# A change to a kernel

A Trainium2 kernel in raw Bass. Each change is traced through the code before it is run; then its result is given, and at the end why.

## The inputs

From the reference program:

~~~python
D_MODEL = 1024
BATCH = 1
SEQ = 512
DEPTH = 2
N_A_LAYERS = DEPTH // 2
N_B_LAYERS = DEPTH - N_A_LAYERS
D_FF = 2816
RMS_EPS = 1e-6
RWKV_HEAD = 64
RWKV_HEADS = D_MODEL // RWKV_HEAD
DECAY_LORA = 64
AAA_LORA = 64
GATE_LORA = 128
GN_EPS = 64e-5
ATT_HEAD = 64
Q_HEADS = D_MODEL // ATT_HEAD
KV_HEADS = 4
GROUP = Q_HEADS // KV_HEADS
WINDOW = 128
BLOCK = 128
KV_WIDTH = KV_HEADS * ATT_HEAD
MASK_VALUE = -1e30
DEPTH_2 = 1
SB_HEADS = 8
SB_HEAD_DIM = 64
SB_WIDTH = SB_HEADS * SB_HEAD_DIM
MLA_HEADS = 8
MLA_NOPE_DIM = 64
MLA_ROPE_DIM = 32
MLA_V_DIM = 64
MLA_Q_RANK = 384
MLA_KV_RANK = 256
MLA_WIDTH = MLA_HEADS * MLA_V_DIM
MLA_QK_DIM = MLA_NOPE_DIM + MLA_ROPE_DIM
Q_BLOCK = 128
ROPE_BASE = 10000.0
EPS = 1e-6
SPLITS = (SB_WIDTH, SB_WIDTH, SB_WIDTH, SB_WIDTH,
          MLA_Q_RANK, MLA_KV_RANK, MLA_ROPE_DIM, MLA_WIDTH,
          D_MODEL, D_MODEL)
IN_WIDTH = int(sum(SPLITS))
SPLIT_POINTS = tuple(int(v) for v in np.cumsum(SPLITS)[:-1])
def setup_inputs(seed=0):
    out = dict(first_inputs(seed))
    for name, value in second_inputs(seed + 1).items():
        if name != "x":
            out[name + "_2"] = value
    return out
def setup_inputs(seed=0):
    import zlib
    import numpy as np
    out = dict(_drawn_inputs(seed))
    spreads = {}
    factors = {'rwkv_w1': 8.0,
     'rwkv_w2': 8.0,
     'attn_b_q': 5.999,
     'attn_sinks': 3.903,
     'b_ada_2': 8.0,
     'norm_gain_2': 8.0,
     'q_norm_gain_2': 8.0,
     'w_uq_2': 8.0,
     'kv_norm_gain_2': 8.0,
     'w_ukv_2': 4.923,
     'w_branch_b_2': 4.798,
     'final_norm_gain_2': 2.786}
    for name, (base, spread) in spreads.items():
        noise = np.random.default_rng([zlib.crc32(name.encode()), seed]).standard_normal(out[name].shape)
        drawn = base * np.exp(spread * noise) if base else spread * noise
        out[name] = __import__('jax').numpy.asarray(drawn.astype(out[name].dtype))
    for name, factor in factors.items():
        out[name] = (out[name] * factor).astype(out[name].dtype)
    return out
~~~

## The kernel

This version passes the check below. Parts that the changes do not touch are left out, as marked.

~~~python
from contextlib import ExitStack
import numpy as np
import concourse.bass as bass
from concourse import mybir
ALU = mybir.AluOpType
ACT = mybir.ActivationFunctionType
F32 = mybir.dt.float32
F32R = mybir.dt.float32r
P = 128
T = 512
D = 1024
KT = D // P
FF = 2816
FT = FF // P
UC = 512
RS = 4
RW = 4
TT = T // P
EPS = 1e-6
CH = 64
CHUNKS = T // CH
HEADS = D // 64
KV = 256
# ... lines 24 to 30 left out
FB = FF * 2 // UC
SETB, SETA = 1, 0
# ... lines 33 to 35 left out
def ffn_units(w_in, w_out):
    half = UC // 2
    gate, up = w_in[:, :FF].reshape(D, FB, half), w_in[:, FF:].reshape(D, FB, half)
    first = np.concatenate([gate, up], 2).reshape(D, FB * UC)
# ... lines 40 to 43 left out
        self.at, self.parts, self.n = {}, [], 0
    def add(self, name, tiles):
        self.at[name] = self.n
# ... lines 47 to 67 left out
VEC = vector_table()
def rwkv_units(w1, a1, g1, w_rkv, w2, a2, g2, w_o):
    inner = np.concatenate([w1, a1, g1, w1, a1, g1], 1)
    outer = np.zeros((2, P, D), np.float32)
    outer[0, 0:64], outer[1, 64:P] = w2, a2
    return [in_units(inner), in_units(w_rkv[1]), in_units(outer[0]), in_units(outer[1]), in_units(w_rkv[0]),
            in_units(w_rkv[2]), in_units(g2), in_units(w_o)]
# ... lines 75 to 81 stand in the diff
    return table
def heads_tables():
    head = np.arange(D) // 64
    spread = (head[None, :] == np.arange(HEADS)[:, None]).astype(np.float32).reshape(HEADS, KT, P)
    rows, columns = np.zeros((P, KT, P), np.float32), np.zeros((P, KT, 32), np.float32)
    for g in range(4):
        rows[32 * g:32 * g + HEADS] = spread
    columns[:, :, 0:HEADS] = spread.transpose(2, 1, 0)
    return columns, rows
def program(nc, xT, weights, vectors, masks_in, gather_in, spread_in, rows_in, window_in, ada_in, pos_in, rope_in, fold_in,
            tri_in, mask_a_in, mask_b_in, out):
    n_units = weights.shape[0]
    with ExitStack() as ctx:
        place = [-(-nc.sbuf_base // 64) * 64]
        def sb(name, shape, dt=F32, at=None):
            size = int(np.prod(shape[1:])) * 4
            size = -(-size // 64) * 64
            offset = place[0] if at is None else at
            if at is None:
                place[0] += size
            assert offset + size <= nc.sbuf_usable_end, (name, offset + size)
            t = nc.alloc_sbuf_tensor_at(name, shape, dt, offset=offset)
            where[name] = offset
            return t
        where = {}
# ... lines 107 to 114 left out
        ident = sb("ident", [P, P])
        ones = sb("ones", [P, P])
        eps = sb("eps", [P, 1])
        sq = sb("sq", [P, 2, T])
# ... lines 119 to 121 left out
        diag = sb("diag", [P, TT, P])
        rstd = sb("rstd", [P, T])
# ... lines 124 to 126 left out
        mid_hi = sb("mid_hi", [P, FT, T], F32R)
        mid_lo = sb("mid_lo", [P, FT, T], F32R)
        place[0] += 64
        masks = sb("masks", [P, 10, CH])
        rows = sb("rows", [P, KV + 16])
# ... lines 132 to 169 left out
        def unit_products(pe, outs, hi, lo, first, last, n, i=None, per=0):
# ... lines 171 to 180 left out
        class Steps:
            def __init__(self, name, labels):
                self.sem, self.at, self.told = sem(name), {l if isinstance(l, tuple) else (l,): j + 1 for j, l in enumerate(labels)}, 0
                assert len(self.at) == len(labels), name
            def __call__(self, *label, i=None, k=0, m=1):
                return self.sem, count(self.at[label] + k * len(self.at), i, m * len(self.at))
            def tell(self, *label):
                self.told = self.told % len(self.at) + 1
                assert self.at[label] == self.told, (label, self.told)
                return self.sem, 1
# ... lines 191 to 211 left out
        def square(act, nm, j, src, **bias):
# ... lines 213 to 215 left out
            act.activation(sq[:, j % 2, :], src, ACT.Square, **bias).then_inc(sq_ready, 1)
        def add_square(dve, nm, j):
            if j in nm.summed:
                return
            first = all(i in nm.summed for i in range(j))
# ... lines 221 to 356 left out
        def input_parts_scalar(act, s, updates):
            for k in range(KT):
# ... lines 359 to 362 left out
                gain = "kv_norm" if s.kv is not None else s.gain_in
                act.activation(x_hi[:, k, :], h[:, k, :], ACT.Copy, scale=vcol(gain, k)).then_inc(x_hi_ready, 1)
                square(act, s.pre, k, h[:, k, :])
            if s.kv is not None:
                for k in range(KT):
                    act.wait_ge(w_used, s.kv + k + 1)
                    act.activation(x_hi[:, k, :], h[:, k, :], ACT.Copy, scale=vcol(s.gain_in, k)).then_inc(x_hi_ready, 1)
# ... lines 370 to 391 left out
        def ffn_scalar(act, s):
            norm_root(act, s.pre, bank[s.pre_at][0], D)
            act.wait_ge(wide_ready, s.pre.index + 1)
            act.activation(rstd[:], bank[s.pre_at][1][:], ACT.Copy).then_inc(rstd_ready, 1)
            def block(b, i=None):
# ... lines 397 to 399 left out
                for p in range(2):
# ... lines 401 to 403 left out
                    act.activation(o, u_buf[:, p, :], ACT.Copy).then_inc(mid_hi_ready, 1)
# ... lines 405 to 409 left out
        def ffn_vector(dve, s):
# ... lines 411 to 413 left out
            def block(b, set_, i=None):
                dve.wait_ge(w_used, count(s.u0 + (b + 1) * KT, i, 2 * KT))
                dve.wait_ge(rstd_ready, s.rs + 1)
                for p in range(2):
                    dve.tensor_tensor(g_buf[:, p, :], bank[set_][p][:], rstd[:], ALU.mult).then_inc(bank_read, 1)
                for p in range(2):
                    if b:
                        dve.wait_ge(mid_lo_ready, count(s.mid0 + 2 * b + p - 1, i, 4))
                    dve.tensor_tensor(u_buf[:, p, :], bank[set_][2 + p][:], rstd[:], ALU.mult).then_inc(bank_read, 1)
# ... lines 423 to 426 left out
                for p in range(2):
                    dve.wait_ge(mid_hi_ready, count(s.mid0 + 2 * b + p + 1, i, 4))
                    tile = slice(2 * b + p, 2 * b + p + 1) if i is None else bass.ds(i * 4 + (2 * b + p), 1)
                    lo, hi = (x[:, tile, :].rearrange("p a t -> p (a t)") for x in (mid_lo, mid_hi))
# ... lines 431 to 436 left out
            output_vector(dve, s)
        def update_f(dve, s, k):
            if k == 0:
                dve.wait_ge(wide_ready, s.post.index + 1)
                dve.wait_ge(f_ready, s.h0 + KT)
            dve.tensor_tensor(f[:, k, :], f[:, k, :], bank[s.post_at][1][:], ALU.mult).then_inc(tmp_ready, 1)
        def update_h(dve, s, k):
            dve.wait_ge(tmp_ready, s.h0 + k + 1)
            dve.tensor_tensor(h[:, k, :], h[:, k, :], f[:, k, :], ALU.add).then_inc(h_ready, 1)
        r_arr = sb("r_arr", [P, KT, T], at=where["mid_hi"])
        k_arr = sb("k_arr", [P, KT, T], at=where["r_arr"] + 4 * KT * T)
        v_arr = sb("v_arr", [P, TT, D], at=where["k_arr"] + 4 * KT * T)
        s_arr = sb("s_arr", [P, KT, T], at=where["v_arr"] + 4 * KT * T)
        u_arr = sb("u_arr", [P, KT, T + 1], at=where["s_arr"] + 4 * KT * T)
        tg_hi = sb("tg_hi", [P, T], F32R, at=where["u_arr"] + 16448)
        tg_lo = sb("tg_lo", [P, T], F32R, at=where["tg_hi"] + 4 * T)
        assert where["tg_lo"] + 4 * T <= where["mid_hi"] + 2 * 4 * FT * T
        a_arr = sb("a_arr", [P, KT, T], at=where["f"])
        wa_hi = sb("wa_hi", [P, T], F32R)
        wa_lo = sb("wa_lo", [P, T], F32R)
        reset = sb("reset", [P, T])
        omu = sb("omu", [P, 7 * KT])
        head_a = sb("head_a", [P, T])
        head_b = sb("head_b", [P, T], at=where["rstd"])
        head_c = sb("head_c", [HEADS, T], at=where["diag"])
# ... lines 462 to 465 left out
        wa_raw, tg_raw = v_arr[:, 0, 0:T], v_arr[:, 1, 0:T]
        u_hi = sb("u_hi", [P, KT, T + 1], F32R, at=where["r_arr"])
        u_lo = sb("u_lo", [P, KT, T + 1], F32R, at=where["v_arr"])
# ... lines 469 to 476 left out
        def chunks(t):
            return t.rearrange("p (c t) -> p c t", t=CH)
        def middle(t):
            return chunks(t[:])[:, :, CH // 2 - 1:CH // 2]
        grown = [sb(f"grown{j}", [P, T], at=where["u_arr"] + 12288 + 4 * T * j) for j in range(2)]
        def square_of(k):
            return v_arr[:, k, 0:T] if k < 4 else v_arr[:, k - 4, T:]
        def grown_of(k):
            return v_arr[:, k if k < 4 else k % 2, T:] if k < 6 else grown[k - 6][:]
        at_ = [where["x_hi"]]
        def pair_buffer(name, shape):
            t = sb(name, shape, at=at_[0])
            at_[0] += 4 * int(np.prod(shape[1:]))
            assert at_[0] <= where["x_hi"] + 2 * 4 * KT * T
            return t
        def core_buffer(name, shape, home, shift=0):
            return sb(name, shape, at=where[home] + shift)
        invs = [core_buffer(f"inv{p}", [P, 2, 8, CH], "u_arr", 4096 * p) for p in range(2)]
        mixed_a, solved, turned = (core_buffer(n, [P, 2, 8, P], "x_hi", 8192 * (j + 1)) for j, n in enumerate(("mixed_a", "solved", "turned")))
# ... lines 496 to 506 stand in the diff
                self.n_lora = first_unit
                self.n_k = first_unit + KT
                self.n_lora2 = self.n_k + 2 * KT
                self.n_r = self.n_lora2 + 4
                self.n_v = self.n_r + 2 * KT
                self.n_g = self.n_v + 2 * KT
                self.u1 = self.n_g + 2
                self.rows = KT
# ... lines 515 to 530 left out
        rv = Steps("rwkv_dve", ["zero", "reset", "reset0", "gn_eps"] + [("u_lo", k) for k in each] + ["wa_lo", "tg_lo"] +
                   [(n, 0) for n in PREP[:3]] + ["max", "rec"] + [(n, 0) for n in PREP[3:]] + [(n, k) for k in (1, 2) for n in PREP] + [("R", k) for k in range(3)] + [(n, k) for k in range(3, KT) for n in PREP + ["R"]])
# ... lines 533 to 540 left out
        def rwkv_tensor(pe, s):
# ... lines 542 to 545 left out
            for k in each:
# ... lines 547 to 549 left out
                for back in two:
                    t = slice(1 - back, T + 1 - back)
                    for j in two:
                        c = slice((2 * back + j) * P, (2 * back + j + 1) * P)
                        first, last = k == 0 and back == 0, k == KT - 1 and back == 1
# ... lines 555 to 566 left out
            pe.wait_ge(*rv("wa_lo"))
# ... lines 568 to 623 left out
        def rwkv_scalar(act, s):
# ... lines 625 to 629 left out
            for k in each:
                act.wait_ge(u_ready, k + 1)
                act.activation(u_hi[:, k, :], u_arr[:, k, :], ACT.Copy).then_inc(*ra.tell("u_hi", k))
            def mix(q):
# ... lines 634 to 637 left out
                act.activation(sq[:, q % 2, :], u_arr[:, k, 0:T], ACT.Copy, scale=vcol(f"mu{i}", k)).then_inc(mix_ready, 1)
            def tile(q):
# ... lines 640 to 644 left out
                act.activation(x_hi[:, q % KT, :], sq[:, q % 2, :], ACT.Copy).then_inc(x_hi_ready, 1)
# ... lines 646 to 650 left out
            act.activation(wa_raw[64:P, :], bank[SETB][0][64:P, :], ACT.Copy).then_inc(*ra.tell("a_in"))
# ... lines 652 to 680 left out
            def factors(k):
# ... lines 682 to 684 left out
                act.activation(t_gate[:], a_arr[:, k, :], ACT.Identity, scale=vcol("k_a", k), bias=omu[:, 6 * KT + k:6 * KT + k + 1]).then_inc(*ra.tell("gate", k))
                act.wait_ge(*rv("cm", k))
                if k:
                    act.wait_ge(*rv("A", k - 1))
                if k >= 4:
                    act.wait_ge(*rv("R", k - 4 if k < 6 else k - 2))
# ... lines 691 to 695 left out
            def r_out(b):
                act.wait_ge(w_used, s.n_r + (b + 1) * KT)
                for m in range(4):
                    act.activation(r_arr[:, 4 * b + m, :], all_banks[R_BANKS[b][m]][:], ACT.Copy).then_inc(*ra.tell("r", 4 * b + m))
            def v_out(b):
                act.wait_ge(w_used, s.n_v + (b + 1) * KT)
                if b:
                    act.wait_ge(*rv("R", 5))
                for t in range(TT):
                    act.activation(v_arr[:, t, b * T:(b + 1) * T], all_banks[V_BANKS[b][t]][:], ACT.Copy).then_inc(*ra.tell("v", b, t))
# ... lines 706 to 721 left out
        def rwkv_vector(dve, s):
# ... lines 723 to 726 left out
            dve.memset(reset[:].rearrange("p (c t) -> p c t", t=CH)[:, :, 0:1], 0.0).then_inc(*rv.tell("reset0"))
# ... lines 728 to 739 left out
            def mixing(q):
# ... lines 741 to 743 left out
                dve.scalar_tensor_tensor(out=sq[:, q % 2, :], in0=u_arr[:, k, 1:T + 1], scalar=omu[:, i * KT + k:i * KT + k + 1],
                                         in1=sq[:, q % 2, :], op0=ALU.mult, op1=ALU.add).then_inc(mixed, 1)
# ... lines 746 to 756 left out
            dve.tensor_tensor(wa_lo[:], wa_raw, wa_hi[:].bitcast(F32), ALU.subtract).then_inc(*rv.tell("wa_lo"))
            dve.tensor_tensor(tg_lo[:], tg_raw, tg_hi[:].bitcast(F32), ALU.subtract).then_inc(*rv.tell("tg_lo"))
            for q in range(KT, 2 * KT):
                tile(q)
            def prepare(k):
# ... lines 762 to 764 left out
                dve.tensor_tensor_scan(t_cum[:], reset[:], s_arr[:, k, :], 0.0, ALU.mult, ALU.add).then_inc(*rv.tell("cum", k))
                dve.wait_ge(*rv("cum", k))
                dve.tensor_tensor(chunks(t_mid[:]), chunks(t_cum[:]), middle(t_cum).to_broadcast([P, CHUNKS, CH]), ALU.subtract).then_inc(*rv.tell("cm", k))
                dve.wait_ge(*rv("cm", k))
                dve.tensor_tensor(fac_log[:, k, 0:CHUNKS - 1], chunks(t_mid[:])[:, 0:CHUNKS - 1, CH - 1],
                                  chunks(t_cum[:])[:, 1:CHUNKS, CH // 2 - 1], ALU.add).then_inc(*rv.tell("fl", k))
# ... lines 771 to 776 left out
                if k:
                    dve.wait_ge(*rv("A", k - 1))
# ... lines 779 to 781 left out
                dve.tensor_tensor(k_arr[:, k, :], t_gate[:], k_arr[:, k, :], ALU.mult).then_inc(*rv.tell("k2", k))
                dve.wait_ge(*rv("kk", k))
                dve.tensor_tensor(a_arr[:, k, :], t_kk[:], a_arr[:, k, :], ALU.mult).then_inc(*rv.tell("b", k))
                dve.wait_ge(*ra("E0", k))
                dve.wait_ge(*rv("b", k))
                dve.tensor_tensor(k_arr[:, k, :], k_arr[:, k, :], t_em[:], ALU.mult).then_inc(*rv.tell("K", k))
                dve.tensor_tensor(a_arr[:, k, :], a_arr[:, k, :], t_em[:], ALU.mult).then_inc(*rv.tell("B", k))
# ... lines 789 to 791 left out
                dve.scalar_tensor_tensor(out=queries_[:, :, 1:CH], in0=keys[:, :, 1:CH], scalar=-1.0, in1=chunks(grown_of(k))[:, :, 0:CH - 1],
                                         op0=ALU.mult, op1=ALU.mult).then_inc(*rv.tell("A", k))
            def queries(k):
                dve.wait_ge(*ra("r", k))
                dve.wait_ge(*ra("Ep", k))
                dve.tensor_tensor(r_arr[:, k, :], r_arr[:, k, :], grown_of(k), ALU.mult).then_inc(*rv.tell("R", k))
# ... lines 798 to 807 left out
            for k in range(4, KT):
                prepare(k)
                queries(k)
        LEVELS = range(1, 6)
        LAST = CHUNKS - 1
        QUADS = KT // 2
        two = range(2)
# ... lines 815 to 823 stand in the diff
            for m in range(QUADS + 1):
                exists = lambda back: 0 <= m + back < QUADS
                def fill(l, n):
                    name, back, *more = FILL[l, n]
# ... lines 828 to 834 stand in the diff
                    return
                for l in LEVELS:
                    for u in two:
                        yield from [("z", m, l, u)] * exists(0) + fill(l, u)
# ... lines 839 to 849 stand in the diff
        def half(j):
            return slice(j * 64, (j + 1) * 64)
        def chunk(c):
            return slice(c * CH, (c + 1) * CH)
        def slot(j, q):
            return 4 * j + q
        def eight(t):
            return t.rearrange("p (n t) -> p n t", t=CH)
        def by_tile(t):
            return t.rearrange("p (u q t) -> p u q t", u=2, t=CH)
        def pair_chunks(t, m, p):
            return t[:, 2 * m:2 * m + 2, :].rearrange("p u (q c t) -> p u q c t", c=2, t=CH)[:, :, :, p, :]
        def mask(j, n):
            return masks[:, j:j + 1, :].rearrange("p (a b) t -> p a b t", b=1).to_broadcast([P, 2, n, CH])
        def left_columns(t, l, h_=0):
            return t.rearrange("p n (g h w) -> p n g h w", h=2, w=2 ** l)[:, :, :, h_, :]
        def core_tensor(pe, s):
            z_bank, x_bank, one, other = bank[SETA][0:2], bank[SETA][2:4], bank[SETB][0:2], bank[SETB][2:4]
            values = lambda m, u, p, j, q: v_arr[half(p), q, (2 * m + u) * P + 64 * j:(2 * m + u) * P + 64 * (j + 1)]
            def gram(banks, m, left, right, cross):
                for u in two:
                    for q in four:
                        for p in two:
                            for j in two:
                                t = chunk(2 * q + p)
                                yield_ = pe.matmul(banks[j][half(p ^ cross), chunk(4 * u + q)], left[half(j), 2 * m + u, t],
                                                   ident[half(j), half(j)] if right is None else right[half(j), 2 * m + u, t], start=True, stop=True)
                return yield_
            def transposed(banks, m, source):
                for u in two:
                    for q in four:
                        done = pe.transpose(banks[u][:, q * P:(q + 1) * P], source[:, 2 * m + u, q * P:(q + 1) * P], ident[:])
                return done
            def tokens(banks, m, products):
                for u in two:
                    for q in four:
                        for n, product in enumerate(products):
                            for p in two:
                                for j in two:
                                    lhs, rhs = product(u, p, j, q)
                                    done = pe.matmul(banks[p][half(j), chunk(4 * u + q)], lhs, rhs, start=n == 0, stop=n == len(products) - 1)
                return done
            for st in STAGES:
                name, m = st[0:2]
                if name == "bonus":
# ... lines 895 to 914 stand in the diff
                        pe.wait_ge(*ra("v", 1, TT - 1))
                    for u in two:
                        for q in four:
                            t = chunk(2 * q + p)
                            for turn in two:
                                for j in two:
                                    a, b = s_arr[half(j), 2 * m + u, t], a_arr[half(j), 2 * m + u, t]
                                    done = pe.matmul(banks[j][half(p ^ turn), chunk(4 * u + q)], b if turn else a, a if turn else b,
                                                     start=True, stop=True)
                    done.then_inc(*cp.tell(*st))
                elif name == "z":
# ... lines 926 to 932 stand in the diff
                            pe.wait_ge(*cv("z", m, l - 1, 1, 1))
                    if u:
                        pe.wait_ge(*cv("z", m, l, 0, 1))
                    for n in range(8):
                        for p in two:
                            done = pe.matmul(z_bank[p][half(1 - p), u * 256 + n * 32:u * 256 + (n + 1) * 32], e_mat[half(p), u, n, :],
                                             left_columns(invs[p][half(p), u, n:n + 1, :], l), start=True, stop=True)
                    done.then_inc(*cp.tell(*st))
                elif name == "x":
                    l, u = st[2:]
                    pe.wait_ge(*cv("z", m, l, u, 1))
                    pe.wait_ge(*cg("fill", m, l, u))
                    if u:
                        pe.wait_ge(*ca("x", m, l, 0, 1))
                    elif l > 1:
                        pe.wait_ge(*ca("x", m, l - 1, 1, 1))
# ... lines 949 to 956 left out
                    done.then_inc(*cp.tell(*st))
                elif name == "solve":
                    pe.wait_ge(*ca("x", m, 5, 1, 1))
                    pe.wait_ge(*cv("mak_v", m, 1, 1))
                    for u in two:
                        for n in range(8):
                            done = pe.matmul((one, other)[u][n // 4][:, n % 4 * P:(n % 4 + 1) * P], turned[:, u, n, :], mixed_a[:, u, n, :],
                                             start=True, stop=True)
                    done.then_inc(*cp.tell(*st))
                elif name == "gain":
                    pe.wait_ge(*cv("solve", m, 1))
                    pe.wait_ge(*ca("solve", m, 1))
                    tokens(one, m, [lambda u, p, j, q: (solved[half(p), u, slot(j, q), CH:], b_tok[half(p), u, slot(j, q), :])]).then_inc(*cp.tell(*st))
                elif name == "gift":
                    tokens(other, m, [lambda u, p, j, q: (k_tok[half(p), u, slot(j, q), :], values(m, u, p, j, q)),
                                      lambda u, p, j, q: (b_tok[half(p), u, slot(j, q), :], solved[half(p), u, slot(j, q), 0:CH])]).then_inc(*cp.tell(*st))
                elif name == "query":
                    pe.wait_ge(*cv("gain", m, 1))
                    tokens(one, m, [lambda u, p, j, q: (solved[half(p), u, slot(j, q), CH:], mrb[half(p), u, slot(j, q), :])]).then_inc(*cp.tell(*st))
                elif name == "own":
# ... lines 977 to 1007 stand in the diff
                                done = pe.matmul((one, other)[u][p][half(1 - p), chunk(slot(j, q))], mak[half(p), u, slot(j, q), :], values(m, u, p, j, q),
                                                 start=True, stop=True)
                    done.then_inc(*cp.tell(*st))
                elif name == "link":
                    c = st[2]
                    if c == 1:
                        if m:
                            pe.wait_ge(*cv("y", m - 1, 1, 1))
                        pe.wait_ge(*ca("gift", m, 2))
                        pe.wait_ge(*cv("gift", m, 0))
                    else:
                        pe.wait_ge(*ca("link", m, c - 1, 1))
                        pe.wait_ge(*cv("link", m, c - 1, 1))
                    for u in two:
                        for j in two:
                            pe.matmul(z_bank[j][half(j), chunk(u)], ident[half(j), half(j)], k_arr[half(j), 2 * m + u, chunk(c)],
# ... lines 1024 to 1028 left out
                    done.then_inc(*cp.tell(*st))
                elif name == "y":
                    u = st[2]
                    if u:
                        pe.wait_ge(*cv("y", m, 0, 1))
                    else:
                        pe.wait_ge(*ca("link", m, 6, 1))
                        pe.wait_ge(*cv("link", m, 6, 1))
# ... lines 1037 to 1039 left out
                    done.then_inc(*cp.tell(*st))
# ... lines 1041 to 1064 left out
        def blank(pool, m):
            if m == 0:
                pool.wait_ge(mixed, len(X_ORDER))
            for u in two:
                if m:
                    pool.wait_ge(*cp("x", m - 1, 5, u))
                for p in two:
                    pool.tensor_copy(invs[p][:, u], masks[:, EYE:EYE + 1, :].to_broadcast([P, 8, CH])).then_inc(*cg.tell("blank", m, u, p))
        def core_pool(pool, s):
            for m in range(QUADS):
                if m:
                    blank(pool, m)
                else:
                    pool.wait_ge(w_used, s.n_v + 2 * KT)
                    pool.wait_ge(*rv("R", KT - 1))
                for l in LEVELS:
                    if (m, l) == (0, 3):
# ... lines 1082 to 1088 stand in the diff
                            pool.wait_ge(*cp("z", m, l - 1, u))
                        pool.tensor_tensor(e_mat[:, u], mab[:, u], masks[:, l:l + 1, :].to_broadcast([P, 8, CH]), ALU.mult).then_inc(*cg.tell("e", m, l, u))
                    for u in two:
                        if l > 1:
                            pool.wait_ge(*cp("x", m, l - 1, u))
                        elif m:
                            pool.wait_ge(*cp("x", m - 1, 5, u))
                        eye = left_columns(masks[:, EYE:EYE + 1, :], l, 1)
                        pool.tensor_copy(left_columns(z_mat[:, u], l, 1), eye.to_broadcast([P, 8, 32 >> l, 2 ** l])).then_inc(*cg.tell("fill", m, l, u))
                    for k in (2 * l - 2, 2 * l - 1):
                        if m == 0 and k < KT:
                            if k >= 2:
                                pool.wait_ge(*cp("bonus", k - 2))
                            pool.tensor_tensor(rk[k % 2][:], r_arr[:, k, :], k_arr[:, k, :], ALU.mult).then_inc(*cg.tell("rk", k))
        def core_scalar(act, s):
            z_bank, x_bank, one, other = bank[SETA][0:2], bank[SETA][2:4], bank[SETB][0:2], bank[SETB][2:4]
            for st in STAGES:
                name, m = st[0:2]
                if st == ("bonus", KT - 1):
                    act.wait_ge(*cp(*st))
# ... lines 1109 to 1119 stand in the diff
                elif name == "x":
                    l, u = st[2:]
                    if m == 0 and l == 5 and u == 0:
                        act.wait_ge(*cg("zero"))
                    for p in two:
                        if l < 5:
                            act.activation(invs[p][:, u], eight(x_bank[1 - p][:]), ACT.Copy).then_inc(*ca.tell(*st, p))
                        else:
                            act.activation(turned[half(1 - p), u, :, half(p)], eight(x_bank[1 - p][half(1 - p), :]), ACT.Copy).then_inc(*ca.tell(*st, p))
                elif name == "gift":
                    for p in two:
                        act.activation(pair_chunks(k_arr, m, p), by_tile(other[p][:]), ACT.Copy).then_inc(*ca.tell(*st, p))
                    act.wait_ge(*ca("gift", m, 0))
                    act.activation(state[:, 0, 1, :], k_arr[:, 2 * m, 0:CH], ACT.Copy, scale=fac[:, 2 * m, 0:1]).then_inc(*ca.tell(*st, 2))
# ... lines 1134 to 1146 stand in the diff
                        act.activation(state[half(0), u, c + 1, :], z_bank[0][half(0), chunk(u)], ACT.Copy,
                                       scale=fac[half(0), 2 * m + u, c:c + 1]).then_inc(*ca.tell(*st, u))
        def core_vector(dve, s):
            z_bank, x_bank, one, other = bank[SETA][0:2], bank[SETA][2:4], bank[SETB][0:2], bank[SETB][2:4]
            dve.wait_ge(*ra("v", 1, TT - 1))
            for st in STAGES:
                name, m = st[0:2]
                if name in ON_DVE:
                    dve.wait_ge(*cp(*st))
# ... lines 1156 to 1162 stand in the diff
                    l, u = st[2:]
                    for p in two:
                        r = half(1 - p)
                        w, g = 2 ** l, 32 >> l
                        dve.tensor_tensor(left_columns(z_mat[r, u], l), z_bank[p][r, 256 * u:256 * (u + 1)].rearrange("p (n g w) -> p n g w", g=g, w=w),
                                          left_columns(masks[r, EYE:EYE + 1, :], l).to_broadcast([64, 8, g, w]), ALU.add).then_inc(*cv.tell(*st, p))
                elif name == "solve":
                    for u in two:
                        dve.tensor_copy(flat(solved[:, u, 4:8, :]), (one, other)[u][1][:]).then_inc(*cv.tell(*st, u))
                elif name == "gain":
                    for p in two:
                        dve.tensor_tensor(pair_chunks(s_arr, m, p), by_tile(one[p][:]), mask(EYE, 4), ALU.add).then_inc(*cv.tell(*st, p))
                elif name == "gift":
                    dve.wait_ge(*ca("gift", m, 0))
                    dve.tensor_scalar(state[:, 1, 1, :], k_arr[:, 2 * m + 1, 0:CH], fac[:, 2 * m + 1, 0:1], None, ALU.mult).then_inc(*cv.tell(*st, 0))
# ... lines 1178 to 1187 stand in the diff
                        r = half(1 - p)
                        dve.tensor_copy(mixed_a[r, u, :, 0:CH], eight((one, other)[u][p][r, :])).then_inc(*cv.tell(*st, p))
                elif name == "link":
                    c = st[2]
                    for u in two:
                        dve.tensor_scalar(state[half(1), u, c + 1, :], z_bank[1][half(1), chunk(u)], fac[half(1), 2 * m + u, c:c + 1], None,
                                          ALU.mult).then_inc(*cv.tell(*st, u))
                elif name == "y":
                    u = st[2]
                    dve.wait_ge(*ca("own", m, 1))
                    for j in two:
                        o = a_arr[half(j), 2 * m + u, CH:]
                        dve.tensor_tensor(o, z_bank[j][half(j), CH:], o, ALU.add).then_inc(*cv.tell(*st, j))
        gp = Steps("group_pe", ["mean"] + [("mean", k) for k in each] + ["var"] + [("rstd", k) for k in each] + [(n, k) for k in each for n in ("bonus", "vt")])
        ga = Steps("group_act", ["mean"] + [("sq", k) for k in each] + ["root"] + [("vt", k) for k in each])
        gv = Steps("group_dve", [("sub", k) for k in each] + ["rec"] + [(n, k) for k in each for n in ("scale", "gain")] +
                   [(n, k) for k in each for n in ("bv", "add")] + [("gate", k) for k in each])
        def group_tensor(pe, s):
            sa, sb_ = bank[SETA], bank[SETB]
            end = KT - 1
            pe.wait_ge(*cv("y", QUADS - 1, 1, 1))
# ... lines 1209 to 1216 left out
            for k in each:
                pe.wait_ge(*ga("sq", k))
# ... lines 1219 to 1221 left out
            for k in each:
                if k >= 4:
                    pe.wait_ge(*gv("scale", k - 4))
                pe.matmul(sb_[k % 4][:], spread[0:HEADS, k, :], head_b[0:HEADS, :], start=True, stop=True).then_inc(*gp.tell("rstd", k))
            for k in each:
                if k >= 2:
                    pe.wait_ge(*gv("bv", k - 2))
                pe.matmul(sa[2 + k % 2][:], spread[0:HEADS, k, :], head_a[0:HEADS, :], start=True, stop=True).then_inc(*gp.tell("bonus", k))
# ... lines 1230 to 1247 left out
        def group_scalar(act, s):
            sa = bank[SETA]
            act.wait_ge(*gp("mean"))
            act.activation(head_b[0:HEADS, :], sa[0][0:HEADS, :], ACT.Copy, scale=1.0 / 64).then_inc(*ga.tell("mean"))
            for k in each:
                act.wait_ge(*gv("sub", k))
                act.activation(tmp[k][:], a_arr[:, k, :], ACT.Square).then_inc(*ga.tell("sq", k))
            act.wait_ge(*gp("var"))
            act.activation(head_c[:], sa[1][0:HEADS, :], ACT.Sqrt, bias=gn_eps[0:HEADS, :], scale=1.0 / 64).then_inc(*ga.tell("root"))
            for k in each:
                act.wait_ge(*gp("vt", k))
                act.activation(tmp[k][:], sa[k % 2][:], ACT.Copy).then_inc(*ga.tell("vt", k))
            for k in each:
                act.wait_ge(*gv("gate", k))
                act.activation(x_hi[:, k, :], a_arr[:, k, :], ACT.Copy).then_inc(x_hi_ready, 1)
            output_scalar(act, s)
        def group_vector(dve, s):
# ... lines 1265 to 1271 left out
            for k in each:
                dve.wait_ge(*gp("rstd", k))
                dve.tensor_tensor(y(k), y(k), sb_[k % 4][:], ALU.mult).then_inc(*gv.tell("scale", k))
                dve.wait_ge(*gv("scale", k))
                dve.tensor_scalar(y(k), y(k), vcol("gn_g", k), vcol("gn_b", k), ALU.mult, ALU.add).then_inc(*gv.tell("gain", k))
# ... lines 1277 to 1293 left out
        def kv_tensor(pe, s):
            sb_ = bank[SETB]
            for k in each:
# ... lines 1297 to 1299 left out
                first, last, hi, lo = k == 0, k == KT - 1, w_hi[:, n % RW, :], w_lo[:, n % RW, :]
# ... lines 1301 to 1314 left out
        def kv_vector(dve, s):
# ... lines 1316 to 1319 left out
            for m in range(2):
                dve.tensor_tensor(k_sh[:, m, :], sb_[m][:], rstd[:], ALU.mult).then_inc(*kvv.tell("k", m))
# ... lines 1322 to 1324 left out
            for t in range(TT):
                dve.scalar_tensor_tensor(out=v_sh[:, t, :], in0=sb_[2 + t // 2][:, t % 2 * KV:(t % 2 + 1) * KV], scalar=rinv[:, t:t + 1],
                                         in1=rows[:, 0:KV], op0=ALU.mult, op1=ALU.add).then_inc(*kvv.tell("v", t))
# ... lines 1328 to 1772 left out
        def stick_scalar(act, s):
            z_bank = bank[SETB]
# ... lines 1775 to 1797 left out
        def stick_vector(dve, s):
            z_bank = bank[SETB]
# ... lines 1800 to 2218 left out
Q_ORDER = [8 * (t % 2) + t // 2 + 4 * j for t in range(KT) for j in range(2)]
def window_table():
    q, k = np.arange(P)[:, None], np.arange(2 * P)[None, :]
    first, other = k <= q, (k > q) & (k <= q + P)
# ... lines 2223 to 2236 left out
def second_tables():
    p, n = np.arange(P)[:, None], np.arange(P)[None, :]
    rope = np.zeros((P, 4), np.float32)
    rows = np.arange(64, P)
# ... lines 2241 to 2251 left out
def host(i):
# ... lines 2253 to 2266 left out
    rows = np.concatenate([i["b_kv"][KV:], i["attn_sinks"][0][Q_ORDER]])
# ... lines 2268 to 2284 left out
~~~

## The check

Each version is built for the chip and then run in the instruction-level simulator with its race detector on. The run must end, and the outputs must be finite and agree with the reference within bounds. A version can fail by a data race, a semaphore race, a deadlock, NaN or inf, wrong values, a read of memory that it has not written, or a refusal by the build. The simulator fills memory that was never written with NaN and refuses most reads of bytes that still belong to an earlier tile.

## Change 1, to the kernel above

~~~diff
--- before.py
+++ after.py
@@ -75,7 +75,7 @@
 def masks_table():
     s, t = np.arange(CH)[:, None], np.arange(CH)[None, :]
     rows = [(t // b % 2 == 1) & (s // b == t // b - 1) for b in (1, 2, 4, 8, 16, 32)]
-    rows += [rows[0], s < t, s <= t, s == t]
+    rows += [rows[0], s <= t, s < t, s == t]
     table = np.tile(np.stack(rows, 1).astype(np.float32), (2, 1, 1))
     for half, (first, second) in enumerate(((rows[0].T, rows[0]), (rows[0], rows[0].T))):
         table[half * CH:(half + 1) * CH, 0], table[half * CH:(half + 1) * CH, 6] = first, second
@@ -496,11 +496,15 @@
         mak = core_buffer("mak", [P, 2, 8, CH], "solved")
         z_mat, state = (core_buffer(n, [P, 2, 8, CH], "x_hi", 4096 * j) for j, n in enumerate(("z_mat", "state")))
         mab, e_mat = (core_buffer(n, [P, 2, 8, CH], "u_arr", 8192 + 4096 * j) for j, n in enumerate(("mab", "e_mat")))
-        mrb = core_buffer("mrb", [P, 2, 8, CH], "sq")
-        mrk = core_buffer("mrk", [P, 2, 8, CH], "tg_lo", 4 * T)
+        mrk = core_buffer("mrk", [P, 2, 8, CH], "sq")
+        mrb = core_buffer("mrb", [P, 2, 8, CH], "tg_lo", 4 * T)
         b_tok = core_buffer("b_tok", [P, 2, 8, CH], "wa_hi")
         k_tok = core_buffer("k_tok", [P, 2, 8, CH], "diag")
-        assert where["mrk"] + 4096 <= where["masks"] and where["wa_lo"] == where["wa_hi"] + 4 * T and where["rstd"] == where["diag"] + 4 * T
+        span = where["mak"] - where["mrk"]
+        mrk_mak = sb("mrk_mak", [P, 2, span // 4], at=where["mrk"])
+        span = where["s_arr"] - where["r_arr"]
+        r_and_a = sb("r_and_a", [P, 2, span // 4], at=where["r_arr"])
+        assert where["mrb"] + 4096 <= where["masks"] and where["wa_lo"] == where["wa_hi"] + 4 * T and where["rstd"] == where["diag"] + 4 * T
         class Rwkv:
             def __init__(self, first_unit, x_tiles, updates):
                 self.x0, self.h0 = x_tiles, KT * updates
@@ -815,9 +819,9 @@
         four = range(4)
         EYE = 9
         FILL = {(1, 0): ("gain", -1), (1, 1): ("gift", -1), (1, 2): ("query", -1), (1, 3): ("own", -1),
-                (2, 0): ("mak", 0), (2, 1): ("link", -1, 1), (2, 2): ("a_tok", 0), (2, 3): ("link", -1, 2),
-                (3, 0): ("mrb", 0), (3, 1): ("link", -1, 3), (3, 2): ("b_tok", 0), (3, 3): ("link", -1, 4),
-                (4, 0): ("mrk", 0), (4, 1): ("link", -1, 5), (4, 2): ("k_tok", 0), (4, 3): ("link", -1, 6),
+                (2, 0): ("mak_mrk", 0, 0), (2, 1): ("link", -1, 1), (2, 2): ("mak_mrk", 0, 1), (2, 3): ("link", -1, 2),
+                (3, 0): ("mrb", 0), (3, 1): ("link", -1, 3), (3, 2): ("a_tok", 0), (3, 3): ("link", -1, 4),
+                (4, 0): ("b_tok", 0), (4, 1): ("link", -1, 5), (4, 2): ("k_tok", 0), (4, 3): ("link", -1, 6),
                 (5, 0): ("mak_v", 0, 0), (5, 1): ("mak_v", 0, 1), (5, 2): ("y", -1, 0), (5, 3): ("y", -1, 1)}
         BONUS_AT = [(2, 1), (2, 3), (3, 1), (3, 3), (4, 1), (4, 3), (5, 2), (5, 3)]
         def stages():
@@ -828,7 +832,7 @@
                     if m == 0 and (l, n) in BONUS_AT:
                         return [("bonus", BONUS_AT.index((l, n)))]
                     return [(name, m + back, *more)] * exists(back)
-                yield from [("mab", m)] * exists(0) + [("solve", m - 1)] * exists(-1) + [("first", m, p) for p in two] * exists(0)
+                yield from [("first", m, p) for p in (1, 0)] * exists(0) + [("solve", m - 1)] * exists(-1)
                 if m == QUADS:
                     yield from [("gain", m - 1), ("gift", m - 1), ("link", m - 1, 1), ("query", m - 1), ("link", m - 1, 2), ("own", m - 1)]
                     yield from [("link", m - 1, c) for c in range(3, CHUNKS - 1)] + [("y", m - 1, u) for u in two]
@@ -839,11 +843,11 @@
                     for u in two:
                         yield from [("x", m, l, u)] * exists(0) + fill(l, 2 + u)
         STAGES = list(stages())
-        ON_ACT = {"mab": 2, "solve": 2, "x": 2, "gift": 3, "own": 2, "a_tok": 2, "b_tok": 2, "k_tok": 2, "link": 2}
-        ON_DVE = {"first": 2, "solve": 2, "z": 2, "gain": 2, "gift": 1, "query": 2, "mak": 2, "mrb": 2, "mrk": 2, "mak_v": 2, "link": 2, "y": 2}
+        ON_ACT = {"first": 2, "solve": 2, "x": 2, "gift": 3, "own": 2, "a_tok": 2, "b_tok": 2, "k_tok": 2, "link": 2}
+        ON_DVE = {"first": 2, "solve": 2, "z": 2, "gain": 2, "gift": 1, "query": 2, "mak_mrk": 2, "mrb": 2, "mak_v": 2, "link": 2, "y": 2}
         cp = Steps("core_pe", STAGES)
         ca = Steps("core_act", [s_ + (i,) for s_ in STAGES for i in range(1 if s_ == ("bonus", KT - 1) else ON_ACT.get(s_[0], 0))])
-        cv = Steps("core_dve", [s_ + (i,) for s_ in STAGES for i in range(ON_DVE.get(s_[0], 0))])
+        cv = Steps("core_dve", [s_ + (i,) for s_ in STAGES for i in ((1, 0) if s_[0] == "first" else range(ON_DVE.get(s_[0], 0)))])
         cg = Steps("core_pool", [s_ for m in range(QUADS) for s_ in [("blank", m, u, p) for u in two for p in two] +
                                             [t_ for l in LEVELS for t_ in ["zero"] * ((m, l) == (0, 3)) + [(n, m, l, u) for n in ("e", "fill") for u in two] +
                                              [("rk", k) for k in (2 * l - 2, 2 * l - 1) if m == 0 and k < KT]]])
@@ -895,20 +899,17 @@
                     pe.wait_ge(*rg("gather", m))
                     pe.wait_ge(*cg("rk", m))
                     pe.matmul(z_bank[0][0:HEADS, :], r_gather[:, m, :], rk[m % 2][:], start=m == 0, stop=m == KT - 1).then_inc(*cp.tell(*st))
-                elif name == "mab":
-                    if m > 0:
-                        pe.wait_ge(*cv("z", m - 1, 5, 1, 1))
-                    if m == 1:
-                        pe.wait_ge(*ca("bonus", KT - 1, 0))
-                    if m > 1:
-                        pe.wait_ge(*cv("y", m - 2, 1, 1))
-                    pe.wait_ge(*rv("A", 1 if m == 0 else KT - 1))
-                    gram(z_bank, m, a_arr, s_arr, 0).then_inc(*cp.tell(*st))
                 elif name == "first":
                     p = st[2]
                     banks = z_bank if p else x_bank
                     if p:
-                        pe.wait_ge(*ca("mab", m, 1))
+                        if m > 0:
+                            pe.wait_ge(*cv("z", m - 1, 5, 1, 1))
+                        if m == 1:
+                            pe.wait_ge(*ca("bonus", KT - 1, 0))
+                        if m > 1:
+                            pe.wait_ge(*cv("y", m - 2, 1, 1))
+                        pe.wait_ge(*rv("A", 1 if m == 0 else KT - 1))
                     elif m > 0:
                         pe.wait_ge(*ca("x", m - 1, 5, 1, 1))
                     else:
@@ -926,7 +927,7 @@
                     l, u = st[2:]
                     pe.wait_ge(*cg("e", m, l, u))
                     if l == 1:
-                        pe.wait_ge(*cv("first", m, 1, 1))
+                        pe.wait_ge(*cv("first", m, 0, 0))
                     else:
                         pe.wait_ge(*ca("x", m, l - 1, u, 1))
                         if u == 0:
@@ -977,31 +978,39 @@
                     pe.wait_ge(*ca("gift", m, 1))
                     tokens(other, m, [lambda u, p, j, q: (values(m, u, p, j, q), mrk[half(p), u, slot(j, q), :]),
                                       lambda u, p, j, q: (solved[half(p), u, slot(j, q), 0:CH], mrb[half(p), u, slot(j, q), :])]).then_inc(*cp.tell(*st))
-                elif name == "mak":
-                    if m:
-                        pe.wait_ge(*cv("query", m - 1, 1))
+                elif name == "mak_mrk":
+                    u = st[2]
+                    if m == 0:
+                        pe.wait_ge(*rv("R", KT - 1))
                     else:
-                        pe.wait_ge(*rv("R", KT - 1))
-                    gram(one, m, k_arr, s_arr, 0).then_inc(*cp.tell(*st))
+                        pe.wait_ge(*(ca("own", m - 1, 1) if u else cv("query", m - 1, 1)))
+                    for q in four:
+                        for p in two:
+                            for j in two:
+                                t = chunk(2 * q + p)
+                                c = (2 * m + u) * T + (2 * q + p) * CH
+                                done = pe.matmul((one, other)[u][j][half(p), q * P:(q + 1) * P].rearrange("p (w t) -> p w t", w=2), k_arr[half(j), 2 * m + u, t],
+                                                 r_and_a[half(j), :, c:c + CH], start=True, stop=True)
+                    done.then_inc(*cp.tell(*st))
+                elif name == "mrb":
+                    pe.wait_ge(*cv("mak_mrk", m, 0, 1))
+                    gram(one, m, a_arr, r_arr, 0).then_inc(*cp.tell(*st))
                 elif name == "a_tok":
-                    if m:
-                        pe.wait_ge(*ca("own", m - 1, 1))
-                    gram(other, m, s_arr, None, 1).then_inc(*cp.tell(*st))
-                elif name == "mrb":
-                    pe.wait_ge(*cv("mak", m, 1))
-                    gram(one, m, a_arr, r_arr, 0).then_inc(*cp.tell(*st))
+                    pe.wait_ge(*cv("mak_mrk", m, 1, 1))
+                    for u in two:
+                        for q in four:
+                            for p in two:
+                                done = pe.matmul(other[u][half(1 - p), q * P:(q + 1) * P], s_arr[:, 2 * m + u, chunk(2 * q + p)], ident[:], start=True, stop=True)
+                    done.then_inc(*cp.tell(*st))
                 elif name == "b_tok":
+                    pe.wait_ge(*cv("mrb", m, 1))
+                    transposed(one, m, a_arr).then_inc(*cp.tell(*st))
+                elif name == "k_tok":
                     pe.wait_ge(*ca("a_tok", m, 1))
-                    transposed(other, m, a_arr).then_inc(*cp.tell(*st))
-                elif name == "mrk":
-                    pe.wait_ge(*cv("mrb", m, 1))
-                    gram(one, m, k_arr, r_arr, 0).then_inc(*cp.tell(*st))
-                elif name == "k_tok":
-                    pe.wait_ge(*ca("b_tok", m, 1))
                     transposed(other, m, k_arr).then_inc(*cp.tell(*st))
                 elif name == "mak_v":
                     u = st[2]
-                    pe.wait_ge(*(ca("k_tok", m, 1) if u else cv("mrk", m, 1)))
+                    pe.wait_ge(*ca("k_tok" if u else "b_tok", m, 1))
                     for j in two:
                         for q in four:
                             for p in two:
@@ -1082,7 +1091,7 @@
                         pool.memset(turned[:], 0.0).then_inc(*cg.tell("zero"))
                     for u in two:
                         if l == 1:
-                            pool.wait_ge(*ca("mab", m, 1))
+                            pool.wait_ge(*ca("first", m, 0, 1))
                             if m:
                                 pool.wait_ge(*cp("z", m - 1, 5, u))
                         else:
@@ -1109,11 +1118,14 @@
                     act.activation(head_a[0:HEADS, :], z_bank[0][0:HEADS, :], ACT.Copy).then_inc(*ca.tell(*st, 0))
                 if name in ON_ACT:
                     act.wait_ge(*cp(*st))
-                if name == "mab":
-                    if m:
+                if name == "first":
+                    p = st[2]
+                    if m and p:
                         act.wait_ge(*cg("e", m - 1, 5, 1))
                     for j in two:
-                        act.activation(mab[:, :, 4 * j:4 * j + 4, :], by_tile(z_bank[j][:]), ACT.Copy).then_inc(*ca.tell(*st, j))
+                        if j:
+                            act.wait_ge(*cv(*st, 1))
+                        act.activation(mab[half(p), :, 4 * j:4 * j + 4, :], by_tile((z_bank if p else x_bank)[j][half(1 - p), :]), ACT.Copy).then_inc(*ca.tell(*st, j))
                 elif name == "solve":
                     for u in two:
                         act.activation(flat(solved[:, u, 0:4, :]), (one, other)[u][0][:], ACT.Copy).then_inc(*ca.tell(*st, u))
@@ -1134,13 +1146,11 @@
                 elif name == "own":
                     for p in two:
                         act.activation(pair_chunks(a_arr, m, p), by_tile(other[p][:]), ACT.Copy).then_inc(*ca.tell(*st, p))
-                elif name == "a_tok":
-                    for j in two:
-                        act.activation(mixed_a[:, :, 4 * j:4 * j + 4, CH:], by_tile(other[j][:]), ACT.Copy).then_inc(*ca.tell(*st, j))
-                elif name in ("b_tok", "k_tok"):
+                elif name in ("a_tok", "b_tok", "k_tok"):
                     for u in two:
-                        o = (b_tok if name == "b_tok" else k_tok)[:, u].rearrange("p (j q) t -> p q j t", j=2)
-                        act.activation(o, other[u][:].rearrange("p (q j t) -> p q j t", j=2, t=CH), ACT.Copy).then_inc(*ca.tell(*st, u))
+                        o = {"a_tok": mixed_a[:, u, :, CH:], "b_tok": b_tok[:, u], "k_tok": k_tok[:, u]}[name].rearrange("p (j q) t -> p q j t", j=2)
+                        source = (one if name == "b_tok" else other)[u]
+                        act.activation(o, source[:].rearrange("p (q j t) -> p q j t", j=2, t=CH), ACT.Copy).then_inc(*ca.tell(*st, u))
                 elif name == "link":
                     c = st[2]
                     for u in two:
@@ -1156,7 +1166,9 @@
                 if name == "first":
                     p = st[2]
                     dve.wait_ge(*cg("blank", m, 1, 1))
-                    for j in two:
+                    for j in (1, 0):
+                        if j == 0:
+                            dve.wait_ge(*ca(*st, 0))
                         dve.copy_predicated(invs[p][:, :, 4 * j:4 * j + 4, :], mask(6 if p else 0, 4).bitcast(mybir.dt.int32),
                                             by_tile((z_bank if p else x_bank)[j][:])).then_inc(*cv.tell(*st, j))
                 elif name == "z":
@@ -1178,10 +1190,16 @@
                 elif name == "query":
                     for p in two:
                         dve.tensor_tensor(pair_chunks(r_arr, m, p), by_tile(one[p][:]), pair_chunks(r_arr, m, p), ALU.add).then_inc(*cv.tell(*st, p))
-                elif name in ("mak", "mrb", "mrk"):
+                elif name == "mak_mrk":
+                    u = st[2]
                     for j in two:
-                        o = {"mak": mak, "mrb": mrb, "mrk": mrk}[name][:, :, 4 * j:4 * j + 4, :]
-                        dve.tensor_tensor(o, by_tile(one[j][:]), mask(7 if name == "mak" else 8, 4), ALU.mult).then_inc(*cv.tell(*st, j))
+                        c = (8 * u + 4 * j) * CH
+                        both = masks[:, 7:9, :].rearrange("p (a w) t -> p a w t", a=1).to_broadcast([P, 4, 2, CH])
+                        dve.tensor_tensor(mrk_mak[:, :, c:c + 4 * CH].rearrange("p w (q t) -> p q w t", t=CH),
+                                          (one, other)[u][j][:].rearrange("p (q w t) -> p q w t", w=2, t=CH), both, ALU.mult).then_inc(*cv.tell(*st, j))
+                elif name == "mrb":
+                    for j in two:
+                        dve.tensor_tensor(mrb[:, :, 4 * j:4 * j + 4, :], by_tile(one[j][:]), mask(7, 4), ALU.mult).then_inc(*cv.tell(*st, j))
                 elif name == "mak_v":
                     u = st[2]
                     for p in two:
~~~

### Trace

1. The hunks in order.
 - `masks_table`: rows 7 and 8 swap, so 7 is `s <= t` and 8 is `s < t`.
 - Buffers: `mrk` moves to `sq`, `mrb` to `tg_lo + 4T`; new aliases `mrk_mak` and `r_and_a`; the end assert names `mrb`.
 - `FILL`, `stages`, `ON_ACT`, `ON_DVE`, `cv` labels: `mab` goes; `first` runs p = 1, 0 ahead of `solve`; `mak_mrk` (u = 0, 1) replaces `mak` and `mrk`.
 - PE: `first` takes the `mab` waits; `z` waits on `first, 0, 0`; `mak_mrk`, `mrb`, `a_tok`, `b_tok`, `k_tok`, `mak_v` change banks or waits.
 - Pool: `e` at l == 1 waits on ACT's `first`.
 - ACT: `first` fills `mab`; the three token copies share one form.
 - DVE: `first` goes j = 1, 0; `mak_mrk` and `mrb` evacuate with new masks.

2. Masks. `mak` used row 7 and `mrk`, `mrb` used row 8. Now `masks[:, 7:9, :]` gives w = 0 `s <= t` and w = 1 `s < t`, while `mrb` uses `mask(7, 4)`. In `mrk_mak`, w = 0 is `mrk` and w = 1 is `mak`, so each keeps its old triangle. `EYE` is still 9 and row 6 is unmoved. Every printed user agrees.

3. Alias `r_and_a`. From `r_arr` through `k_arr` and `v_arr` to `s_arr` is 3 × 16384 = 49152 bytes, so the plane step is 12288 elements, which fits 16 bits. Total size is 98304 against 90112 for the two mid buffers. Does it pass the allocator's end? The 64-byte gap, `masks` 2560, `rows` 1088, `wa_hi` and `wa_lo` 4096, and `reset` 2048 already reach 99968, so it ends inside allocated space. Columns used reach only `c + 64` ≤ 4096: plane 0 is `r_arr` and plane 1 is `s_arr`. Partitions come from dim 0 alone, as the Trainium skill's SBUF page requires; the second dimension steps inside the row, in the alias itself.

4. Alias `mrk_mak`. The base is `sq` and plane 1 is `solved`, which is `x_hi + 16384`. This needs `x_hi` above `sq`; its allocation line is left out, so the sign of the span is not printed. The swap of homes is consistent with that order. Offset `c = (8u + 4j) * 64`: u = 1, j = 1 gives 768, plus q × 64, matching `[u, 4j + q]`.

5. `mak_mrk` product. For m = 1, u = 1, q = 2, p = 1, j = 0: c = 3 × 512 + 5 × 64 = 1856, which is tile 3, chunk 5. `k_arr[half(0), 3, chunk(5)]` is 64 × 64; the moving operand is 64 × 2 × 64; output is `other[0][half(1), 256:384]`, r in the first 64 columns and a in the next. DVE reads `(q w t)` as [128, 4, 2, 64], with one PSUM input and three free dimensions in each operand. Values equal the old two grams.

6. Banks of the fill chain. `one`: `query(m-1)` is evacuated by DVE, then `mak_mrk 0` waits `cv("query", m-1, 1)`; `mrb` waits `cv("mak_mrk", m, 0, 1)`; `b_tok` waits `cv("mrb", m, 1)`; `mak_v 0` waits `ca("b_tok", m, 1)`. `other`: `mak_mrk 1` waits `ca("own", m-1, 1)`, `a_tok` waits `cv("mak_mrk", m, 1, 1)`, `k_tok` waits `ca("a_tok", m, 1)`, `mak_v 1` waits on `k_tok`. At m = 0 both parts wait `rv("R", KT-1)`. Each evacuation precedes the next write.

7. Buffer reuse. Could DVE overwrite `mrk` or the `solved` bytes under `mak` while `own(m-1)` reads them? DVE writes only after `cp("mak_mrk", m, 0)`, behind `own(m-1)` on PE; the Trainium skill's TensorE page says matmuls start and complete in program order. That closes it, and covers `mrb`, `b_tok`, `k_tok` and `mixed_a` too. Reads: `mak` is covered by the wait at `a_tok`, `mrb` by the wait at `b_tok`, `b_tok` and `k_tok` by the waits at `mak_v`.

8. New `a_tok`. `s_arr[:, 2m+u, chunk]` is 128 × 64 against full `ident`, landing in `half(1-p)`, columns q × 128 + j × 64 + d. The ACT copy maps `(q j t)` to slot `4j + q`. The old cross form gave the same partitions and slots. `b_tok` reads `one`, where `transposed(one, ...)` wrote.

9. `mab` from `first`. With turn = 1, the product is `b` against `a`, meaning `a_arr` then `s_arr`, in `half(1-p)`; that is the old `gram(z_bank, m, a_arr, s_arr, 0)` value for chunk 2q + p. ACT reads `half(1-p)` and writes `half(p)`, starting at 0 and 64. The Trainium skill does not list a rule against differing start partitions on ScalarE; each operand has one start address.

10. Do ACT and DVE meet on a bank? DVE takes j = 1, then waits `ca(first, m, p, 0)` before j = 0; ACT takes j = 0, then waits `cv(first, m, p, 1)` before j = 1. Never the same bank, and neither first access depends on the other, so there is no cycle. Labels `(1, 0)` match DVE's tell order; ACT tells 0, 1.

11. Bank release after `first`. `z` at l = 1 waits `cg("e")`, which waits `ca("first", m, 0, 1)`, the last ACT read, and `cv("first", m, 0, 0)`, the last DVE read. `x` follows `z`. Before p = 1, `first` carries the three old z-bank waits and `rv("A", ...)`; p = 0 keeps `ca("x", m-1, 5, 1, 1)`. The old `mab` overwrite guard, `cg("e", m-1, 5, 1)`, stands at p = 1 ahead of both writes.

12. Moving `solve(m-1)` behind `first(m)`. `solve` uses the SETB pairs and `first` the SETA pairs. Blank for m needs `cp("x", m-1, 5, u)`, already issued before. PE, ACT and DVE walk the same `STAGES`, and no wait among them points forward. At m = 4 only `solve` and the tail remain. For m = 0 the bonus slots, such as (2, 1) and (5, 3), hit none of the m-own fills.

13. No fault follows from the printed lines. The riskiest access is the paired ACT/DVE read of the `first` banks, closed by `act.wait_ge(*cv(*st, 1))` with `dve.wait_ge(*ca(*st, 0))`. What remains uncertain is the unprinted placement behind `mrk_mak`. The forecast is a pass.

Verdict before the run: it passes the check (chance of passing: 87 in 100).

### Result

The version read memory that it had not written, or went out of bounds.

~~~text
RuntimeError: Attempt to read data for sbuf tensor r_and_a_129 (id: 86) accessed memory that's potentially conflicting with
  - r_arr_75 (line 103, 
~~~

## Trying a fix

The message says that a read through `r_and_a_129` met bytes potentially conflicting with `r_arr_75`; it is cut after "line 103,". The moving operand of `mak_mrk` is `r_and_a[half(j), :, c:c + CH]`, but those bytes were last written through `r_arr` and `s_arr`, for instance by the `R` product in `queries`. The added `r_and_a` allocation is a third name which never writes them, so its read is refused although the addresses are right. The `mrk_mak` allocation has the reverse slip: DVE writes through it, while `own` reads `mrk` and `mak_v` reads `mak`. A repair can give each pair one tensor, with its members as views. That keeps the paired matmul and evacuation. `r_arr` and `s_arr` become views where first defined, so unprinted users bind to them too.

~~~diff
--- before.py
+++ after.py
@@ -444,8 +444,9 @@
             dve.wait_ge(tmp_ready, s.h0 + k + 1)
             dve.tensor_tensor(h[:, k, :], h[:, k, :], f[:, k, :], ALU.add).then_inc(h_ready, 1)
-        r_arr = sb("r_arr", [P, KT, T], at=where["mid_hi"])
+        r_and_a = sb("r_and_a", [P, 2, 3 * KT * T], at=where["mid_hi"])
+        r_arr, s_arr = (r_and_a[:, w, 0:KT * T].rearrange("p (k t) -> p k t", t=T) for w in range(2))
+        where["r_arr"], where["s_arr"] = where["r_and_a"], where["r_and_a"] + 3 * 4 * KT * T
         k_arr = sb("k_arr", [P, KT, T], at=where["r_arr"] + 4 * KT * T)
         v_arr = sb("v_arr", [P, TT, D], at=where["k_arr"] + 4 * KT * T)
-        s_arr = sb("s_arr", [P, KT, T], at=where["v_arr"] + 4 * KT * T)
         u_arr = sb("u_arr", [P, KT, T + 1], at=where["s_arr"] + 4 * KT * T)
         tg_hi = sb("tg_hi", [P, T], F32R, at=where["u_arr"] + 16448)
@@ -494,15 +495,12 @@
         invs = [core_buffer(f"inv{p}", [P, 2, 8, CH], "u_arr", 4096 * p) for p in range(2)]
         mixed_a, solved, turned = (core_buffer(n, [P, 2, 8, P], "x_hi", 8192 * (j + 1)) for j, n in enumerate(("mixed_a", "solved", "turned")))
-        mak = core_buffer("mak", [P, 2, 8, CH], "solved")
         z_mat, state = (core_buffer(n, [P, 2, 8, CH], "x_hi", 4096 * j) for j, n in enumerate(("z_mat", "state")))
         mab, e_mat = (core_buffer(n, [P, 2, 8, CH], "u_arr", 8192 + 4096 * j) for j, n in enumerate(("mab", "e_mat")))
-        mrk = core_buffer("mrk", [P, 2, 8, CH], "sq")
         mrb = core_buffer("mrb", [P, 2, 8, CH], "tg_lo", 4 * T)
         b_tok = core_buffer("b_tok", [P, 2, 8, CH], "wa_hi")
         k_tok = core_buffer("k_tok", [P, 2, 8, CH], "diag")
-        span = where["mak"] - where["mrk"]
-        mrk_mak = sb("mrk_mak", [P, 2, span // 4], at=where["mrk"])
-        span = where["s_arr"] - where["r_arr"]
-        r_and_a = sb("r_and_a", [P, 2, span // 4], at=where["r_arr"])
+        span = where["solved"] - where["sq"]
+        mrk_mak = sb("mrk_mak", [P, 2, span // 4], at=where["sq"])
+        mrk, mak = (mrk_mak[:, w, 0:16 * CH].rearrange("p (u n t) -> p u n t", u=2, t=CH) for w in range(2))
         assert where["mrb"] + 4096 <= where["masks"] and where["wa_lo"] == where["wa_hi"] + 4 * T and where["rstd"] == where["diag"] + 4 * T
         class Rwkv:
~~~

Every printed write and read of the four buffers now goes through the tensor that the paired access names. Addresses, sizes and semaphore counts stay as they were: the plane step of `r_and_a` is still 12288 elements. `wa_raw[64:P, :]` already slices a view by partition, so the printed indexing should build. The risks are a left-out line that needs a tensor rather than a view, a check less exact than per byte, and a later fault hidden so far. A pass is likely. Chance of passing: 77 in 100.

The patched version passed the check.

The pass confirms that the two shared tensors with views are accepted; the patched version was not run on a chip. The bytes, operands, waits and instructions are those of the failing version, so the patch only quiets the check about naming. It adds no order and gives up no part of the change: the paired matmul and the paired evacuation stay. The `mrk_mak` edit was not run alone, so its need is not proven.

## Why change 1 failed

The deciding rule is the check's own text: it "refuses most reads of bytes that still belong to an earlier tile". Before the change, gram read `s_arr` and `r_arr`, and DVE wrote `mak` and `mrk`, each under its own name. A chip would not be harmed by the second name: the Trainium skill's SBUF page has an operand as one start address with steps, and `rv("R", KT - 1)` orders the first read.

The trace in hindsight. Step 3 went wrong in what it left out. Its arithmetic holds, but it took equal addresses for a legal read and never asked who writes `r_and_a` under that name. The printed lines show one definition, one read and no write.

Step 4 made the same omission in reverse for `mrk_mak`, and step 5 passed the operand on shapes and values alone. Step 13's claim that no fault follows from the printed lines is therefore false, and its remaining doubt was about the placement behind `mrk_mak`, where the property to ask about was the name that owns the bytes.

To carry over. When a change lays a new named tensor over bytes that other tensors hold, list for each name its writers and its readers. Most reads under a name that did not write those bytes are refused here even when address and order are right.
